# A change to a kernel

A Trainium2 kernel in raw Bass. Each change is traced through the code before it is run; then its result is given, and at the end why.

## The inputs

From the reference program:

~~~python
D_MODEL = 1024
BATCH = 1
SEQ = 512
DEPTH = 2
N_META = 16
MLA_HEADS = 8
Q_LORA = 384
KV_LORA = 256
QK_NOPE = 64
QK_ROPE = 32
V_HEAD = 64
ROPE_THETA = 10000.0
Q_BLOCK = 128
HG_HEADS = 4
HG_KDIM = 128
HG_VDIM = 128
HG_CHUNK = 64
D_FF = 2816
EPS = 1e-6
NEG_BIG = -1e30
F_MIN = 1e-20
MLA_WIDTH = MLA_HEADS * V_HEAD
HG_FWIDTH = HG_HEADS * HG_KDIM
HG_WIDTH = HG_HEADS * HG_VDIM
IN_SPLITS = (Q_LORA, KV_LORA, QK_ROPE, HG_FWIDTH, HG_FWIDTH, HG_WIDTH, HG_WIDTH, D_MODEL, D_MODEL)
D_IN = sum(IN_SPLITS)
DEPTH_2 = 1
SSM_WIDTH = D_MODEL // 2
SSM_GROUP = 16
SSM_GROUPS = SSM_WIDTH // SSM_GROUP
SSM_STATE = 64
N_HEADS = 8
HEAD_DIM = 64
ATTN_WIDTH = N_HEADS * HEAD_DIM
KV_DIM = HEAD_DIM
IDX_HEADS = 4
IDX_DIM = 64
INDEX_TOPK = 256
N_BRANCH = 2
D_FF_2 = -(-8 * D_MODEL // (3 * 256)) * 256
RMS_EPS = 1e-6
DT_MIN = 1e-3
DT_MAX = 1e-1
IN_SIZES = (SSM_WIDTH, ATTN_WIDTH, KV_DIM, KV_DIM, IDX_HEADS * IDX_DIM, IDX_DIM, IDX_HEADS, N_BRANCH * D_MODEL)
def setup_inputs(seed=0):
    out = dict(first_inputs(seed))
    for name, value in second_inputs(seed + 1).items():
        if name != "x":
            out[name + "_2"] = value
    return out
def setup_inputs(seed=0):
    import zlib
    import numpy as np
    out = dict(_drawn_inputs(seed))
    spreads = {}
    factors = {'ffn1_norm': 3.308,
     'mix_norm': 3.058,
     'q_norm': 8.0,
     'kv_norm': 8.0,
     'hg_lb_raw': 2.827,
     'hg_norm': 4.759,
     'ffn2_norm': 3.972,
     'norm1_g_2': 4.723,
     'A_re_2': 64.0,
     'A_im_2': 36.392,
     'log_dt_2': 36.976,
     'B_re_2': 51.296,
     'B_im_2': 51.168,
     'C_re_2': 51.352,
     'C_im_2': 51.816,
     'b_glu_2': 44.317,
     'q_norm_g_2': 8.0,
     'k_norm_g_2': 8.0,
     'idx_k_norm_g_2': 7.672,
     'norm2_g_2': 3.569}
    for name, (base, spread) in spreads.items():
        noise = np.random.default_rng([zlib.crc32(name.encode()), seed]).standard_normal(out[name].shape)
        drawn = base * np.exp(spread * noise) if base else spread * noise
        out[name] = __import__('jax').numpy.asarray(drawn.astype(out[name].dtype))
    for name, factor in factors.items():
        out[name] = (out[name] * factor).astype(out[name].dtype)
    return out
~~~

## The kernel

This version passes the check below. Parts that the changes do not touch are left out, as marked.

~~~python
from contextlib import ExitStack
import itertools
import numpy as np
import concourse.bass as bass
from concourse import mybir
F32 = mybir.dt.float32
F32R = mybir.dt.float32r
I32 = mybir.dt.int32
ALU = mybir.AluOpType
ACT = mybir.ActivationFunctionType
AX = mybir.AxisListType.X
P = 128
# ... lines 13 to 23 left out
HG = 4
# ... lines 25 to 31 left out
NEG = -1e30
TAKEN = -3e38
# ... lines 34 to 78 left out
C_PH = C_KIDX + CH + 1
# ... lines 80 to 100 left out
def build(nc, a, out):
    with ExitStack() as ctx:
        place = [16512]
        def at(name, shape, dt=F32, offset=None):
# ... lines 105 to 133 left out
        nmx = at("nmx", [P, 48])
        rsum = at("rsum", [P, 2, 8])
# ... lines 136 to 170 left out
        S = {n: ctx.enter_context(nc.semaphore(n)) for n in ("apart warm s5v_in gate_sig gates_in split_hi split_done gemm_done evacuated norm_act x_ready ss_done rms_done rstd_ok "
# ... lines 172 to 177 left out
                  "sq_act sq_ok n2_sq n2_ss n2_rms n2_inv n2_done f_var vm_done vm_copied pool_step coef_ok rel_done is_done rel_used negm_ok rq_ok stored").split()}
# ... lines 179 to 247 left out
        negq = [negr[:, 64 * i * (i + 1):64 * (i + 1) * (i + 2)] for i in range(4)]
# ... lines 249 to 284 left out
            def ends(self, n, slot):
                return self.done[n][slot]
        class PlanHG(Plan):
            def __init__(self, steps, pattern, whole, silu, sig, f):
                self.silu, self.sig, self.f = silu, sig, f
                super().__init__(steps, lambda n: (KD, sum(pattern(n))) if n in whole else pattern(n), [(U_HG + q, KD) for q in range(16)])
        PLANS = (PlanHG(40, lambda n: ((0, 3), (0, 3), (0, 2))[n % 3] if n < 39 else (0, 0), (0, 24, 33), 23, 32, 34),
                 PlanHG(32, lambda n: (0, 4) if n < 26 else (0, 0), (0, 16, 24), 15, 23, 25))
        GATE_AT = (0, 1, 5, 7, 9, 11, 13, 15, 17, 19, 21, 23, 25, 29, 31, 33)
        OUT_AT = (3,) + GATE_AT[2:] + (35,)
        def real(l):
            return (N_META, SEQ) if l == DEPTH - 1 else (0, T1)
        IN2 = (10, 11, 12, 9, 8, 0, 1, 2, 3, 4, 5, 6, 7)
        KI, VW, K2, U0, Q0 = 2, 3, 4, 5, 9
        EARLY = 2
        LATE = EARLY + 7
        MORE2 = [(U_GATE2 + g, KD) for g in range(LATE, 16)] + [(U_GLU + j, 4) for j in range(4)] + [(U_PROJ2 + m, 4) for m in range(KD - 2)]
        GELU_AT, GLU_AT, HT_AT = 9, 13, 20
        def slices2(n):
            if n == 0:
                return 8, 3
            if n < 8:
                return 2, 2
            if n < 10:
                return 2, 1
            if n == 10:
                return 6, 3
            if n == 11:
                return 2, 1
            if n < 17:
                return 2, 1
            if n < 20:
                return 1, 0
            return (1, 1) if n < 30 else (1 if n == 30 else 0, 0)
        pbuf = [tmp[:, i * T1:(i + 1) * T1] for i in range(2)]
        ptbuf = [tmp[:, 2 * T1 + i * 640:2 * T1 + (i + 1) * 640].rearrange("p (c t) -> p c t", c=5) for i in range(2)]
        osb = tmp[:, 2336:2848]
        class Attn:
            def __init__(self, tt, name, sets, first=0):
                self.tt, self.first, self.groups = tt, first, len(tt) - first
                self.n = self.groups * HEADS
                self.sets = sets
                self.sem = {}
                self.meta = tt[0][1] < 128
                for s in "s_done max_done p_done pt_done pt_copied pv_done osb_ok mt_done mt_copied pm_done".split():
                    self.sem[s] = ctx.enter_context(nc.semaphore(f"{name}_{s}"))
                self.chunks = []
                for step in range(self.n):
                    i = first + step // HEADS
                    self.chunks.append([c for c in range(i + 1) if tt[c][1] == 128 or i == 0])
            def at(self, n):
                return self.first + n // HEADS, n % HEADS
            def score(self, n):
                return self.sets[n % 2]
            def turned(self, n, x, rows, sz):
                return bank[2][0:rows, x * 128:x * 128 + sz]
            def last(self, n):
                i, h = self.at(n)
                return self.meta and i > 0 and h == HEADS - 1
            def shared(self, n):
                return self.score(n)[:, 1, 384:512]
        vmeta, pmeta, tmeta = rstd2, ybuf[:, 0:256], ybuf[:, 256:512]
        at1 = [Attn(TT1, f"mla{l}", (aux45, pair[1]), int(l == DEPTH - 1)) for l in range(DEPTH)]
        PLAN2 = Plan(32, slices2, MORE2)
        at2 = Attn(TT2, "dsa", (aux45[:, 0:1, :], aux45[:, 1:2, :]))
        def rounds_until(A, n):
            return n + 1 + sum(1 for i in range(A.groups) if HEADS * i + HEADS + 1 < n)
# ... lines 352 to 358 stand in the diff
            def load(l, k, src, kt, i=0):
                sp.wait_ge(S["gemm_done"], U(l, k, i) + 1)
                apart(sp)
                sp.dma_start(raw[:, k % SPL, 0:kt * P].rearrange("p (k m) -> p k m", k=kt), src).then_inc(raw_loaded[k % SPL], 16)
            def cols(w, l, k0, kt, c0):
                if l is None:
                    v = w[k0 * P:(k0 + kt) * P, :].rearrange("(k p) m -> p k m", p=P)
                    return v[:, :, bass.ds(c0, P)]
                v = w[:, k0 * P:(k0 + kt) * P, :].rearrange("l (k p) m -> l p k m", p=P)
                return v[bass.ds(l, 1), :, :, bass.ds(c0, P)].rearrange("l p k m -> (l p) k m")
            def ffn(l, ub, gate, up, down, up0):
                f0, k = 0, ub
                for nf in SEGS:
                    with sp.Fori(0, nf // 2) as i:
                        for j in range(2):
                            f, kj = f0 + j, k + 2 * j
                            load(l, kj, cols(gate, l, 0, KD, f * P + i * (2 * P)), KD, i)
                            load(l, kj + 1, cols(up, l, 0, KD, up0 + f * P + i * (2 * P)), KD, i)
                    k += 2 * nf
                    with sp.Fori(0, KD // 4) as i:
                        for j in range(4):
                            load(l, k + j, cols(down, l, f0, nf, j * P + i * (4 * P)), nf, i)
                    k += KD
                    f0 += nf
            def ffn_w(l, ub, gate, up, down, up0, hold=False):
                for j in range(PLAIN):
                    load(l, ub + 2 * j, cols(gate, l, 0, KD, j * P), KD)
                    if hold and j == 0:
                        sp.wait_ge(h_in[3], 16)
                    load(l, ub + 2 * j + 1, cols(up, l, 0, KD, up0 + j * P), KD)
                for g in range(1, 4):
                    k = ub + W_FIRST + 16 * (g - 1)
                    with sp.Fori(0, 4) as i:
                        load(l, k, cols(up, l, 0, KD, up0 + BLOCK * g * P + i * P), KD, i)
                        load(l, k + 1, cols(gate, l, 0, KD, BLOCK * g * P + i * P), KD, i)
                        for j in range(2):
                            load(l, k + 2 + j, cols(down, l, BLOCK * (g - 1), BLOCK, j * P + i * (2 * P)), BLOCK, i)
                for t, k, ms in singles():
                    load(l, ub + k, cols(up, l, 0, KD, up0 + (PLAIN + t) * P), KD)
                    load(l, ub + k + 1, cols(gate, l, 0, KD, (PLAIN + t) * P), KD)
                    for j, m in enumerate(ms):
                        load(l, ub + k + 2 + j, cols(down, l, 3 * BLOCK, BLOCK, m * P), BLOCK)
                k = ub + W_END
                with sp.Fori(0, KD // 4) as i:
                    for j in range(4):
                        load(l, k + j, cols(down, l, 4 * BLOCK, W_TAIL, j * P + i * (4 * P)), W_TAIL, i)
            def tiles(l, ub, w, n, kt, c0=0):
                with sp.Fori(0, n // 4) as i:
                    for j in range(4):
                        load(l, ub + j, cols(w, l, 0, kt, c0 + j * P + i * (4 * P)), kt, i)
            for l in range(DEPTH):
                ffn_w(l, U_F1, a["ffn1_w_gu"], a["ffn1_w_gu"], a["ffn1_w_down"], DFF, l == 0)
                for j in range(KQ + KKV):
                    load(l, U_C + j, cols(a["w_in"], l, 0, KD, j * P), KD)
                load(l, U_C + 5, cols(a["w_kpe"], l, 0, KD, 0), KD)
                for j in range(6):
                    load(l, U_UQ + j, cols(a["w_uq"], l, 0, KQ, j * P), KQ)
                for j in range(8):
                    load(l, U_UKV + j, cols(a["w_ukv"], l, 0, KKV, (j // 2 + j % 2 * 4) * P), KKV)
                h0 = QLORA + KVLORA + ROPE
                for n, sec in enumerate((0, 3, 1, 2)):
                    for j in range(4):
                        load(l, U_HG + 4 * n + j, cols(a["w_in"], l, 0, KD, h0 + sec * 512 + j * P), KD)
                tiles(l, U_GATE, a["w_in"], 2 * KD, KD, h0 + 2048)
                tiles(l, U_PROJ, a["w_proj_attn"], KD, 4)
                tiles(l, U_PROJ + KD, a["w_proj_rec"], KD, 4)
                tiles(l, U_WO, a["w_out"], KD, KD)
# ... lines 426 to 435 left out
        def _(pool):
# ... lines 437 to 497 left out
            def tables(b):
                if b == 0:
                    pool.wait_ge(S["coef_ok"], 1)
                for tab, na, nb, xr, xi, kn in ((WW[b % 2], 0, 1, Dr, Di, CH), (EE[b % 2], 2, 3, Cr, Ci, CH + 1)):
                    if b >= 2:
                        pool.wait_ge(S["mk_done" if kn == CH else "y_done"], b - 1)
                    for g0, n in ((0, 8),) if kn == CH else ((0, 4), (4, 4)):
# ... lines 505 to 513 left out
                        add = nc.gpsimd.tensor_tensor(part, part, t, ALU.add)
                        if g0 + n == 8:
                            add.then_inc(S["tab_ok"], 1)
                            tabs[0] += 1
                            pool.wait_ge(S["tab_ok"], tabs[0])
                        else:
                            pstep(add)
# ... lines 521 to 550 left out
        def _(pe):
# ... lines 552 to 662 left out
            def ffn_w(l, ub, fi, x0, T, nrm, fs):
                th = T // 2
                for j in range(2 * PLAIN):
                    gemm(l, ub + j, KD, (xh, xl), th,
                         ready=(lambda kk: (S["x_ready"], x0 + kk + 1)) if j == 0 else None,
                         sums=((norm_sum, (nrm, T)),) if j == 0 else None)
                n0 = W_PAIRS * fs
                def block(g):
                    o = tiles_of(g)
                    return (ah[:, o:o + BLOCK, :], al[:, o:o + BLOCK, :]), fi * FT + BLOCK * (g + 1)
                for g in range(1, 4):
                    with pe.Fori(0, 4) as i:
                        turn(l, ub + W_FIRST + 16 * (g - 1), n0 + 4 * (g - 1) + i, i, fs, th, *block(g - 1))
                for t, k, ms in singles():
                    turn(l, ub + k, n0 + t, 0, fs, th, *block(3), len(ms), own_pair(t, ub))
                k = ub + W_END
                for part in (range(W_TAIL - 1), (W_TAIL - 1,)):
                    for j in range(2):
                        for kk in part:
                            if j == 0:
                                pe.wait_ge(S["a_ready"], fi * FT + 4 * BLOCK + kk + 1)
                            gemm(l, k + j, W_TAIL, (ah, al), th, part=(kk,))
                for j in range(2, KD):
                    gemm(l, k + j, W_TAIL, (ah, al), th)
            def ffn(l, ub, fi, x0, T, nrm):
                th = T // 2
                k, f0 = ub, 0
                for g, nf in enumerate(SEGS):
                    peel = 0
                    if g == 0:
                        peel = 1
                        for j in range(4 * peel):
                            gemm(l, k + j, KD, (xh, xl), th,
                                 ready=(lambda kk: (S["x_ready"], x0 + kk + 1)) if j == 0 else None,
                                 sums=((norm_sum, (nrm, T)),) if j == 0 else None)
                    with pe.Fori(0, nf // 2 - peel) as i:
                        for j in range(4):
                            gemm(l, k + 4 * peel + j, KD, (xh, xl), th, i)
                    k += 2 * nf
                    with pe.Fori(0, KD // 4) as i:
                        for j in range(4):
                            gemm(l, k + j, nf, (ah, al), th, i,
                                 ready=(lambda kk, f0=f0: (S["a_ready"], fi * FT + f0 + kk + 1)) if j == 0 else None)
                    k += KD
                    f0 += nf
            def proj(l, ub, y, th, yr, t0=0):
                with pe.Fori(0, KD // 4) as i:
                    for j in range(4):
                        gemm(l, ub + j, 4, y, th, i, ready=(lambda kk: (S["yo_ready"], yr + kk + 1)) if j == 0 else None, t0=t0)
            def wo(l, ub, th, m0):
                for part in (range(KD - 1), (KD - 1,)):
                    for j in range(2):
                        for kk in part:
                            if j == 0:
                                pe.wait_ge(S["m_ready"], m0 + kk + 1)
                            gemm(l, ub + j, KD, (mh, ml), th, part=(kk,))
                for j in range(2, KD):
                    gemm(l, ub + j, KD, (mh, ml), th)
            def attention(A, lhs_q, rhs_k, v_of, mask_of, between=None, after=None, tail=None):
                tt, sm = A.tt, A.sem
                ctr = {"r": 0}
                def scores(n):
                    i, h = A.at(n)
                    st, sz = tt[i]
                    K = st + sz
                    wide = K > 512
                    if n >= 2:
# ... lines 730 to 737 stand in the diff
                        mm = nc.tensor.matmul(b[0:sz, 0:c1 - c0], lhs_q(h, st, sz), rhs_k(h, c0, c1), start=True, stop=mask_of(i, c0, c1)[2] is None)
                        m0, m1, msk = mask_of(i, c0, c1)
                        if msk is not None:
                            mm = nc.tensor.matmul(b[0:sz, m0:m1], identr[:, :] if sz == P else ident[0:sz, 0:sz], msk, start=False, stop=True)
                    mm.then_inc(sm["s_done"], 1)
                def round_free():
                    r = ctr["r"]
                    if r:
                        pe.wait_ge(sm["pt_copied"], r)
                        apart(pe)
                    ctr["r"] += 1
                def turn(n):
                    i, h = A.at(n)
                    st, sz = tt[i]
                    pe.wait_ge(sm["p_done"], n + 1)
                    apart(pe)
                    round_free()
                    for x, c in enumerate(A.chunks[n]):
                        ks, kn = tt[c]
                        mm = nc.tensor.transpose(A.turned(n, x, kn, sz), pbuf[n % 2][0:sz, ks:ks + kn], ident[0:sz, 0:sz])
                    mm.then_inc(sm["pt_done"], 1)
                    if A.last(n):
                        nc.tensor.transpose(A.shared(n), pmeta[0:sz, 128 * (i % 2):128 * (i % 2) + 128], ident).then_inc(sm["mt_done"], 1)
                def shared_values(n):
                    i = A.at(n)[0]
                    pe.wait_ge(sm["mt_copied"], i)
                    nc.tensor.matmul(bank[3], tmeta[:, 128 * (i % 2):128 * (i % 2) + 128], vmeta[:, :],
                                     start=False, stop=True).then_inc(sm["pm_done"], 1)
                def values(n):
                    i, h = A.at(n)
                    st, sz = tt[i]
                    if h == 0 and n:
                        pe.wait_ge(sm["osb_ok"], n // HEADS)
                    pe.wait_ge(sm["pt_copied"], rounds_until(A, n))
                    if n < HEADS:
                        apart(pe)
                    own = sorted(A.chunks[n])
                    for x in own:
                        ks, kn = tt[x]
                        mm = nc.tensor.matmul(bank[3][0:sz, h * 64:h * 64 + 64], ptbuf[n % 2][0:kn, x, 0:sz], v_of(x, kn, h),
                                              start=x == own[0] and (h == 0 or i == 0 or not A.meta), stop=x == i and (i == 0 or not A.meta))
                    mm.then_inc(sm["pv_done"], 1)
                    if A.last(n):
                        shared_values(n)
                def turn_out(i):
                    st, sz = tt[i]
                    pe.wait_ge(sm["osb_ok"], i - A.first + 1)
                    round_free()
                    for j in range(4):
                        mm = nc.tensor.transpose(bank[2][:, j * 128:j * 128 + sz], osb[0:sz, j * 128:(j + 1) * 128], ident[0:sz, 0:sz])
                    mm.then_inc(sm["pt_done"], 1)
                scores(0)
                for n in range(A.n):
                    if n + 1 < A.n:
                        scores(n + 1)
                    if between is not None:
                        between(n)
                    turn(n)
                    if after is not None:
                        after(n)
                    if n >= 1:
                        values(n - 1)
                    if n >= 2 and (n - 2) % HEADS == HEADS - 1:
                        turn_out(A.at(n - 2)[0])
                values(A.n - 1)
                if tail is not None:
                    tail(0)
# ... lines 805 to 807 left out
            def v_turns(src, base, tiles=range(len(TT1)), free=None):
                for i in tiles:
# ... lines 810 to 815 left out
                    for j in range(4):
                        mm = nc.tensor.transpose(bank[3 - i % 2][0:sz, j * 128:(j + 1) * 128], src(j, st, sz), ident)
                    mm.then_inc(S["vt_done"], 1)
            for l in range(DEPTH):
# ... lines 820 to 831 left out
                def rotate(u, pa=aux45, src=SG):
                    pe.wait_ge(S["evacuated"], U(l, u) + 1 + PAIRS)
                    for h in range(2):
                        mm = nc.tensor.matmul(pa[:, h, 0:th], rotm, tm(src)[:, h * th:(h + 1) * th], start=True, stop=True)
# ... lines 836 to 875 left out
                attention(at1[l], lambda h, st, sz: qT[:, h, st:st + sz], lambda h, c0, c1: kT[:, h, c0:c1],
# ... lines 877 to 1064 left out
            attention(at2, lambda h, st, sz: q2[64 * (h % 2):64 * (h % 2) + 64, h // 2, st:st + sz],
                      lambda h, c0, c1: kk2[64 * (h % 2):64 * (h % 2) + 64, c0:c1],
# ... lines 1067 to 1072 left out
        def _(act):
# ... lines 1074 to 1077 left out
            nc.scalar.activation(nmx[:, 0:1], nmx[:, 0:1], ACT.Square)
# ... lines 1079 to 1088 left out
            def prep(src, gain, hi, T, sq=SQ):
                nc.scalar.activation(tm(sq, T), src, ACT.Square)
                nc.scalar.activation(hi, src, ACT.Copy, scale=gain).then_inc(S["norm_act"], 1)
            def rms(n, T, width, dst, pa=aux45, e=0, f=1.0):
                act.wait_ge(S["ss_done"], n + 1)
                nc.scalar.activation(halves(dst[:, 0:T], T), pa[:, :, 0:T // 2], ACT.Sqrt, scale=1.0 / (width * f * f),
# ... lines 1095 to 1104 left out
            def w_tile(fs, kk, T, own):
                if kk >= 2:
                    act.wait_ge(S["w_t"], 4 * fs + kk - 1)
                nc.scalar.activation(tm((SQ, SQA)[kk % 2], T), hT[:, kk, T1 - T:T1], ACT.Copy, scale=own(kk)).then_inc(S["w_x"], 1)
# ... lines 1109 to 1194 left out
            def residual_twice(l, ub, nrm, gain, T):
                for m in range(KD):
                    act.wait_ge(S["evacuated"], U(l, ub + m) + 1 + PAIRS)
                    hm = hT[:, m, T1 - T:T1]
                    nc.scalar.activation(xh[:, m, 0:T], hm, ACT.Copy, scale=gain(m)).then_inc(S["norm_act"], 1)
# ... lines 1200 to 1202 left out
                    nc.scalar.activation(tm((SG, US)[m % 2], T), hm, ACT.Square, scale=vec[:, V_GAIN + 48 + m:V_GAIN + 49 + m]).then_inc(S["sq_act"], 1)
                    ahead(l, ub + m)
                act.wait_ge(S["ss_done"], nrm + 1)
                nc.scalar.activation(halves(rstd2[:, :], T), aux45[:, :, 0:T // 2], ACT.Copy, scale=EPS).then_inc(S["f_var"], 1)
# ... lines 1207 to 1212 left out
            def gate(l, ub, g, T, sets):
                act.wait_ge(S["evacuated"], U(l, ub + g) + 1 + PAIRS)
                if l is None:
                    ins = nc.scalar.activation(gst[:, g % 2, 0:T], gst[:, g % 2, 0:T], ACT.Tanh, scale=0.5)
# ... lines 1217 to 1232 left out
            def attention(A, between=None, scale=None):
                tt, sm = A.tt, A.sem
                for n in range(A.n):
                    i, h = A.at(n)
                    st, sz = tt[i]
                    K = st + sz
# ... lines 1239 to 1241 left out
                    if A.meta and i > 0:
                        if h == 0 and i - A.first >= 2:
                            act.wait_ge(sm["mt_done"], i - 2)
                        nc.scalar.activation(pmeta[0:sz, 128 * (i % 2) + 16 * h:128 * (i % 2) + 16 * h + 16], A.score(n)[0:sz, 0, 0:16], ACT.Exp,
                                             bias=nmx[0:sz, n:n + 1])
                    if K > 512:
                        src, dst = A.score(n)[0:sz, :, 0:K // 2], pbuf[n % 2][0:sz, 0:K].rearrange("p (a t) -> p a t", a=2)
                    else:
                        src, dst = A.score(n)[0:sz, 0, 0:K], pbuf[n % 2][0:sz, 0:K]
                    nc.scalar.activation(dst, src, ACT.Exp, bias=nmx[0:sz, n:n + 1], scale=1.0 if scale is None else scale[0:sz, n:n + 1],
                                         accum_out=rsum[0:sz, i % 2, h:h + 1]).then_inc(sm["p_done"], 1)
# ... lines 1253 to 1270 left out
            for l in range(DEPTH):
# ... lines 1272 to 1291 left out
                nc.scalar.activation(rsum[:, 1, 7:8], eps[:, 0:1], ACT.Exp)
                def hg_inputs(n):
# ... lines 1294 to 1301 left out
                    if n == PLANS[l].sig:
                        act.wait_ge(S["evacuated"], U(l, U_HG + 12) + PAIRS)
                        for j in range(4):
                            nc.scalar.activation(HK[:, j, :], HF[:, j, :], ACT.Sigmoid, scale=-1.0)
# ... lines 1306 to 1312 left out
                for i, (st, sz) in enumerate(TT1):
# ... lines 1314 to 1330 left out
                    nc.scalar.activation(HQ[:, :, st:st + sz], bank[2].rearrange("p (h t) -> p h t", h=HG)[:, :, 0:sz],
                                         ACT.Copy, scale=128 ** -0.5).then_inc(S["o_evac"], 1)
# ... lines 1333 to 1337 left out
                nc.scalar.activation(halves(tm(HRMS), T1), aux45[:, :, 0:T1 // 2], ACT.Sqrt,
                                     scale=1.0 / 128, bias=eps[:, 0:1]).then_inc(S["hgrms"], 1)
# ... lines 1340 to 1351 left out
            def s5_tables(g, m):
# ... lines 1353 to 1360 left out
                if (g, m) == (1, 4):
                    act.wait_ge(S["s5_pre"], 2)
                    nc.scalar.activation(PT.rearrange("p n g k -> p (n g k)"), ANG, ACT.Sin, scale=TWO_PI_IN).then_inc(S["act_step"], 1)
# ... lines 1364 to 1370 left out
            nc.scalar.activation(rstd2[:, :], rstd2[:, :], ACT.Sqrt, scale=1.0 / D, bias=eps[:, 3:4]).then_inc(S["rms_done"], 1)
# ... lines 1372 to 1374 left out
            def square2(j):
                src = (ki2, kk2, q2[:, 0, :], q2[:, 1, :], q2[:, 2, :], q2[:, 3, :])[j]
                if j >= 1:
                    act.wait_ge(S["n2_ss"], j)
                nc.scalar.activation(tm(SQ, SEQ), src, ACT.Square).then_inc(S["n2_sq"], 1)
            def rms2(j):
# ... lines 1381 to 1383 left out
                nc.scalar.activation(tm(GS, SEQ), bank[2], ACT.Sqrt, scale=1.0 / 64, bias=eps[:, 0:1]).then_inc(S["n2_rms"], 1)
# ... lines 1385 to 1391 left out
            def relu(n):
                K = 128 * (n // 4 + 2)
# ... lines 1394 to 1396 left out
                nc.scalar.activation(relb[n % 2][:, 0:K], bank[n % 2][:, 0:K], ACT.Relu, scale=1.0 / 16).then_inc(S["rel_done"], 1)
# ... lines 1398 to 1414 left out
            def angles(b):
                act.wait_ge(S["s5_pre"], 3 + b)
                nc.scalar.activation(tmp[:, 0:512], tmp[:, 0:512], ACT.Sin, scale=-TWO_PI_IN, bias=con[:, C_PH + 5:C_PH + 6])
                nc.scalar.activation(tmp[:, 512:1024], tmp[:, 512:1024], ACT.Sin,
                                     scale=con[:, C_PH + 4:C_PH + 5]).then_inc(S["act_step"], 1)
# ... lines 1420 to 1469 left out
            def s5_out(n):
                if n == 27:
                    act.wait_ge(at2.sem["pt_copied"], 29)
# ... lines 1473 to 1496 left out
                if 0 <= j < 4:
                    act.wait_ge(S["evacuated"], U(None, U_GLU + j) + 1 + PAIRS)
                    nc.scalar.activation(glu[j], glu[j], ACT.Tanh, scale=0.5, bias=hbg[:, j:j + 1]).then_inc(S["gl_sig"], 1)
                    ahead(None, U_GLU + j)
                j = n - GLU_AT - 2
                if 0 <= j < 4:
                    act.wait_ge(S["gl_in"], 4 + j + 1)
                    nc.scalar.activation(ah[:, 4 + j, 0:SEQ], glu[j], ACT.Copy, scale=0.5).then_inc(S["gl_hi"], 1)
            act.wait_ge(S["rq_ok"], 1)
            attention(at2, s5_out, rq)
            assert [MORE2[q][0] - U_PROJ2 for n in range(30) for x in range(2) for q in PLAN2.ends(n, x)][-1] == 4
            ahead(None, U_PROJ2 + 5)
            act.wait_ge(at2.sem["pt_copied"], at2.n + at2.groups)
# ... lines 1510 to 1517 left out
        def _(dve):
            step = Seq(dve, S["dve_step"])
            v = nc.vector
            def evac(l, k, dst, scale, th, i=0, alone=False, units=1):
                dve.wait_ge(S["gemm_done"], U(l, k, i) + 1 + SPL)
                v.tensor_tensor(halves(dst, th), psum_pair(0 if alone else k, th), halves(scale, th), ALU.mult).then_inc(S["evacuated"], units)
            def evac_tanh(k, dst, gate):
                dve.wait_ge(S["gemm_done"], U(None, k) + 1 + SPL)
                v.scalar_tensor_tensor(dst, gate, 1.0, psum_pair(k, SEQ // 2).rearrange("p a t -> p (a t)"), ALU.add, ALU.mult).then_inc(S["evacuated"], 1)
            def prep(t, src, gain, hi, lo, T, first, sq=SQ):
# ... lines 1528 to 1530 left out
                else:
                    v.tensor_tensor(tm(SQA, T), tm(SQA, T), tm(sq, T), ALU.add)
                return v.scalar_tensor_tensor(lo, src, gain, hi.bitcast(F32), ALU.mult, ALU.subtract).then_inc(S["x_ready"], 1)
# ... lines 1534 to 1537 left out
            def add_residual(l, k, m, factor, T, i=0, units=1):
                dve.wait_ge(S["gemm_done"], U(l, k, i) + 1 + SPL)
                hm = hT[:, m, T1 - T:T1] if isinstance(m, int) else hT[:, bass.ds(m, 1), T1 - T:T1].rearrange("p o t -> p (o t)")
                v.scalar_tensor_tensor(halves(hm, T // 2), psum_pair(k, T // 2), factor, halves(hm, T // 2),
                                       ALU.mult, ALU.add).then_inc(S["evacuated"], units)
# ... lines 1543 to 1547 left out
            def residual_twice(l, ub, factor, t0, gain, T):
                def tile(m):
# ... lines 1550 to 1556 left out
                    for dst, sq in ((SQA, SQ2[m % 2]), (A32, (SG, US)[m % 2])):
                        if m == 0:
                            ins = v.tensor_copy(tm(dst, T), tm(sq, T))
                        else:
                            ins = v.tensor_tensor(tm(dst, T), tm(dst, T), tm(sq, T), ALU.add)
# ... lines 1562 to 1567 left out
            def w_sums(l, k, n, i):
# ... lines 1569 to 1573 left out
                v.tensor_tensor(s1_, a21, a22, ALU.add).then_inc(S["w_own"], 1)
# ... lines 1575 to 1605 left out
            def turn(l, k, n, i, T, factor, f, tile, ms, following):
# ... lines 1607 to 1615 left out
                v.tensor_tensor(u2_c11, aux[:, 1:3, 0:th], twice(p1), ALU.add).then_inc(S["w_read"], 1)
# ... lines 1617 to 1622 left out
                v.tensor_tensor(halves(tm(SQ, T), th), aux[:, 1:3, 0:th], twice(u2), ALU.add).then_inc(S["w_read"], 1)
                dve.wait_ge(S["gemm_done"], U(l, k + 1, i) + 1 + SPL)
                dve.wait_ge(S["w_read"], n * 2 + 2)
                v.tensor_tensor(halves(tm(GS, T), th), aux[:, 0:2, 0:th], twice(u3), ALU.add).then_inc(S["w_up"], 1)
# ... lines 1627 to 1629 left out
                v.tensor_tensor(tm(US)[:, th:T], aux[:, 3, 0:th], u4, ALU.add).then_inc(S["w_free"], 1)
# ... lines 1631 to 1660 left out
                    if j == 2:
                        w_tlo(fs, 2, th)
                        w_tlo(fs, 3, th)
                        w_sums(l, ub + W_FIRST, n0, 0)
                for g in range(1, 4):
                    with dve.Fori(0, 4) as i:
                        k = ub + W_FIRST + 16 * (g - 1)
                        turn(l, k, n0 + 4 * (g - 1) + i, i, T, factor, fi * FT + BLOCK * g + i, tiles_of(g) + i, (i * 2, i * 2 + 1), k + 4)
                for t, k, ms in singles():
                    turn(l, ub + k, n0 + t, 0, T, factor, fi * FT + PLAIN + t, (PLAIN + t) % (2 * BLOCK), ms,
                         ub + k + 2 + len(ms) if t + 1 < W_PAIRS else None)
                last(ub + W_END)
            def ffn(l, ub, fi, T, factor, last, hook):
                k, f0, th = ub, 0, T // 2
                apart(dve)
                for g, nf in enumerate(SEGS):
                    with dve.Fori(0, nf // 2) as i:
                        for j in range(2):
                            kj, tile = k + 2 * j, j + i * 2
                            evac(l, kj, tm(GS, T), rstd[:, 0:T], th, i)
                            evac(l, kj + 1, tm(US, T), rstd[:, 0:T], th, i)
                            dve.wait_ge(S["evacuated"], U(l, kj + 1, i) + 1 + PAIRS)
                            a_mult(fi * FT + f0 + tile, T)
                            a_lo(fi * FT + f0 + tile, tile, T)
                    k += 2 * nf
                    if g < len(SEGS) - 1:
                        for m in range(KD):
                            add_residual(l, k + m, m, factor, T)
                            hook(g, m)
                    else:
                        last(k)
                    k += KD
                    f0 += nf
            def gate(l, ub, g, T, sets, scale):
                if g >= 2:
                    dve.wait_ge(gate_stored[g % 2], sets * (KD * 16) + g // 2 * 16)
                evac(l, ub + g, gst[:, g % 2, 0:T], scale, T // 2)
            def gated(l, k, m, gates, T):
                if l is None:
                    return evac_tanh(k, gates[:, m, :], gates[:, m, :])
                evac(l, k, gates[:, m, :], gates[:, m, :], T // 2)
            def merged(l, ub, gates, T, m0):
                def lo(m):
                    dve.wait_ge(S["mhi_done"], m0 + m + 1)
                    v.tensor_tensor(ml[:, m, 0:T], tm(MB[m % 2], T), mh[:, m, 0:T].bitcast(F32), ALU.subtract).then_inc(S["m_ready"], 1)
                for m in range(KD):
                    if m >= 2:
                        dve.wait_ge(S["m_ready"], m0 + m - 1)
                    buf = tm(MB[m % 2], T)
                    if l is None:
                        evac_tanh(ub + m, buf, gates[:, KD + m, :])
                    else:
                        evac(l, ub + m, buf, gates[:, KD + m, :], T // 2)
                    dve.wait_ge(S["evacuated"], U(l, ub + m) + 1 + PAIRS)
                    v.tensor_tensor(buf, buf, gates[:, m, :], ALU.add).then_inc(S["m_done"], 1)
                    if m >= 1:
                        lo(m - 1)
                lo(KD - 1)
            def attention(A, out_to, between=None, before=None, scale=None, tail=None):
                tt, sm = A.tt, A.sem
                ctr = {"r": 0}
                def row_max(n):
                    i, h = A.at(n)
                    st, sz = tt[i]
                    K = st + sz
                    dve.wait_ge(sm["s_done"], n + 1)
                    if A is not at2:
                        c0 = K // 2 if K > 512 else 0
# ... lines 1729 to 1738 stand in the diff
                    st, sz = tt[i]
                    chunks = A.chunks[n]
                    ctr["r"] += 1
                    dve.wait_ge(sm["pt_done"], ctr["r"])
                    if n >= 2:
                        dve.wait_ge(sm["pv_done"], n - 1)
                    kn = tt[chunks[0]][1]
                    v.tensor_copy(ptbuf[n % 2][0:kn, chunks[0]:chunks[-1] + 1, 0:sz],
                                  bank[2].rearrange("p (c t) -> p c t", c=4)[0:kn, 0:len(chunks), 0:sz]).then_inc(sm["pt_copied"], 1)
                    if A.last(n):
                        dve.wait_ge(sm["mt_done"], i)
                        v.tensor_copy(tmeta[:, 128 * (i % 2):128 * (i % 2) + 128], A.shared(n)).then_inc(sm["mt_copied"], 1)
                def normalise(i):
                    st, sz = tt[i]
                    dve.wait_ge(sm["pv_done"], (i - A.first + 1) * HEADS)
                    if A.meta and i > 0:
                        dve.wait_ge(sm["pm_done"], i)
                    step(v.reciprocal(rinv[0:sz, i % 2, :], rsum[0:sz, i % 2, :]))
                    v.tensor_tensor(osb[0:sz, :].rearrange("p (h d) -> p h d", h=HEADS),
                                    bank[3][0:sz, :].rearrange("p (h d) -> p h d", h=HEADS),
                                    rinv[0:sz, i % 2, :].unsqueeze(2).broadcast_to([sz, HEADS, 64]), ALU.mult).then_inc(sm["osb_ok"], 1)
                def copy_out(i):
                    st, sz = tt[i]
                    ctr["r"] += 1
                    dve.wait_ge(sm["pt_done"], ctr["r"])
                    v.tensor_copy(out_to[:, :, st:st + sz], bank[2].rearrange("p (j t) -> p j t", j=4)[:, :, 0:sz]).then_inc(sm["pt_copied"], 1)
                    dve.wait_ge(sm["pt_copied"], ctr["r"])
                row_max(0)
                for n in range(A.n):
                    if n + 1 < A.n:
                        row_max(n + 1)
                    if before is not None:
                        before(n)
                    copies(n)
                    if between is not None:
                        between(n)
                    if n >= 1 and (n - 1) % HEADS == HEADS - 1:
                        normalise(A.at(n - 1)[0])
                    if n >= 2 and (n - 2) % HEADS == HEADS - 1:
                        copy_out(A.at(n - 2)[0])
                normalise(len(tt) - 1)
                if tail is not None:
                    tail(0)
                copy_out(len(tt) - 1)
            v.memset(nmx[:, 0:1], 1.0).then_inc(S["warm"], 1)
            dve.wait_ge(S["params_in"], 16)
            for m in range(KD):
                if m >= 1:
                    dve.wait_ge(S["x_ready"], m)
                prep(m, hT[:, m, :], vec[:, V_GAIN + m:V_GAIN + m + 1], xh[:, m, :], xl[:, m, :], T1, m == 0, SQ2[m % 2])
            r0, r1 = (vec[:, V_LAYER + 10 * l + 5:V_LAYER + 10 * l + 9] for l in range(2))
            step(v.tensor_tensor(lbt[:, 0, :], r0, r1, ALU.max))
            v.tensor_tensor(lbt[:, 1, :], r0, lbt[:, 0, :], ALU.subtract)
            v.tensor_tensor(lbt[:, 2, :], r1, lbt[:, 0, :], ALU.subtract).then_inc(S["cur_ok"], 1)
            dve.wait_ge(S["act_step"], 1)
            step(v.tensor_tensor(lbt[:, 3, :], lbt[:, 1, :], lbt[:, 2, :], ALU.add))
            step(v.reciprocal(lbt[:, 4, :], lbt[:, 3, :]))
            step(v.tensor_tensor(lbt[:, 1, :], lbt[:, 1, :], lbt[:, 4, :], ALU.mult))
            step(v.tensor_tensor(lbt[:, 2, :], lbt[:, 2, :], lbt[:, 4, :], ALU.mult))
            step(v.tensor_tensor(lbt[:, 2, :], lbt[:, 1, :], lbt[:, 2, :], ALU.add))
            v.tensor_tensor(lpar[:, 0, 5:9], lbt[:, 1, :], lbt[:, 1, :], ALU.subtract)
            step(v.tensor_tensor(lpar[:, 1, 5:9], lbt[:, 2, :], lbt[:, 1, :], ALU.subtract))
            for l in range(DEPTH):
                v.tensor_scalar(lpar[:, l, 9:13], lpar[:, l, 5:9], -1.0, 1.0, ALU.mult, ALU.add)
                v.tensor_copy(lpar[:, l, 0:5], vec[:, V_LAYER + 10 * l:V_LAYER + 10 * l + 5])
                step(v.tensor_copy(lpar[:, l, 13:14], vec[:, V_LAYER + 10 * l + 9:V_LAYER + 10 * l + 10]))
            dve.wait_ge(S["consts_in"], 16)
            v.tensor_copy(identr[:, :], ident)
# ... lines 1807 to 1809 left out
            for l in range(DEPTH):
# ... lines 1811 to 1824 left out
                def rope(n, pa=aux45, src=SG):
                    dve.wait_ge(S["rot_done"], 3 * l + n + 1)
                    v.tensor_tensor(tm(US), tm(src), con[:, C_COS:C_COS + T1], ALU.mult)
# ... lines 1828 to 1830 left out
                    v.tensor_tensor(tm(ROPED[n]), tm(US), tm(A32), ALU.add).then_inc(S["rope_ready"], 1)
# ... lines 1832 to 1874 left out
                def hg_inputs(n):
                    hg_evac(n, 1)
                    if PLANS[l].f <= n < PLANS[l].f + 4:
                        j = n - PLANS[l].f
                        dve.wait_ge(S["hg_act"], l * 12 + 8 + j + 1)
                        step(v.tensor_scalar(HF[:, j, :], HF[:, j, :], pcur[:, 9 + j:10 + j], pcur[:, 5 + j:6 + j], ALU.mult, ALU.add))
# ... lines 1881 to 1895 left out
                for i, (st, sz) in enumerate(TT1):
# ... lines 1897 to 1899 left out
                    def merge(m, n, sz=sz):
# ... lines 1901 to 1906 left out
                        src = bank[n % 2][0:sz, :].rearrange("p (h t) -> p h t", h=HG)
                        if m == 0:
                            v.copy_predicated(dst, msk.broadcast_to([sz, HG, sz]), src[:, :, 0:sz]).then_inc(S["merged_lv"], 1)
                        else:
                            hm = 1 << (m - 1)
                            nb_ = sz // (2 * hm)
                            v.copy_predicated(dst.rearrange("p h (b m) -> p h b m", m=2 * hm)[:, :, :, hm:],
                                              msk.rearrange("p o (b m) -> p o b m", m=2 * hm)[:, :, :, hm:].broadcast_to([sz, HG, nb_, hm]),
                                              src[:, :, 0:sz // 2].rearrange("p h (b m) -> p h b m", m=hm)).then_inc(S["merged_lv"], 1)
# ... lines 1916 to 1954 left out
                    else:
                        for h in range(HG):
                            ins = v.scalar_tensor_tensor(Sst[:, h, :], Sst[:, h, :], HF[:, h, st + sz - 1:st + sz], ds[:, h, :], ALU.mult, ALU.add)
# ... lines 1958 to 1989 left out
            def reduce_angle(x, t):
                step(v.tensor_scalar(t, x, 1.0 / (2 * np.pi), MAGIC, ALU.mult, ALU.add))
                step(v.tensor_scalar(t, t, MAGIC, None, ALU.subtract))
                for part in (TWO_PI_HI, TWO_PI_MID, TWO_PI_LO):
                    step(v.scalar_tensor_tensor(x, t, -part, x, ALU.mult, ALU.add))
                return v.tensor_scalar(x, x, PI_IN, -PI_IN, ALU.min, ALU.max)
            def turns(y, t):
                step(v.tensor_scalar(t, y, MAGIC, MAGIC, ALU.add, ALU.subtract))
# ... lines 1998 to 2003 left out
            def discretise():
# ... lines 2005 to 2018 left out
                step(v.tensor_scalar(cth, thr, float(np.pi / 2), None, ALU.add))
# ... lines 2020 to 2023 left out
                for n in (1, 2, 3, 0):
                    step(v.tensor_scalar(ang4[:, n], ang4[:, 0], con[:, C_PH + n:C_PH + n + 1], None, ALU.add))
# ... lines 2026 to 2037 left out
                step(v.tensor_tensor(den, c0_, c1_, ALU.add))
                step(v.reciprocal(den, den))
                for dst, (x1, y1), (x2, y2), op in ((cr, (nr, ar), (abi, ai), ALU.add), (ci, (abi, ar), (nr, ai), ALU.subtract)):
# ... lines 2041 to 2047 left out
                for n, (dst, x1, x2, op) in enumerate(((Dr, Br, Bi, ALU.subtract), (Di, Bi, Br, ALU.add))):
# ... lines 2049 to 2069 left out
            v.tensor_tensor(halves(rstd2[:, :], th), aux67[:, :, 0:th], halves(rstd2[:, :], th), ALU.add).then_inc(S["f_var"], 1)
# ... lines 2071 to 2085 left out
            def index_score(n):
                i, h = n // 4 + 1, n % 4
                K = 128 * (i + 1)
                dve.wait_ge(S["rel_done"], n + 1)
                w = vtk[:, i, 64 + h:65 + h]
                if h == 0:
                    v.tensor_scalar(negm[i], relb[n % 2][:, 0:K], w, None, ALU.mult).then_inc(S["rel_used"], 1)
                else:
                    v.scalar_tensor_tensor(negm[i], relb[n % 2][:, 0:K], w, negm[i], ALU.mult, ALU.add).then_inc(S["rel_used"], 1)
                dve.wait_ge(S["rel_used"], n + 1)
                if h == 3:
                    step(v.tensor_tensor(negm[i][:, K - 128:K], negm[i][:, K - 128:K], causal, ALU.add))
            def select():
                for i in range(1, 4):
                    for r in range(TOPK // 8):
                        step(v.max(top8[:, :], negm[i]))
                        step(v.match_replace(negm[i], top8[:, :], negm[i], TAKEN))
                        yield
                    v.tensor_scalar(negq[i], negm[i], TAKEN * 0.5, NEG, ALU.is_gt, ALU.mult).then_inc(S["negm_ok"], 1)
# ... lines 2105 to 2123 left out
            for j in range(13):
# ... lines 2125 to 2131 left out
                if j == VW + 2:
# ... lines 2133 to 2135 left out
                    v.tensor_copy(negq[0], causal).then_inc(S["negm_ok"], 1)
# ... lines 2137 to 2150 left out
            for b in range(4):
# ... lines 2152 to 2155 left out
                step(v.tensor_tensor(x1t, x1t, x2t, ALU.add))
                v.tensor_tensor_scan(z_out, m8, x1t, 0.0, ALU.mult, ALU.add).then_inc(S["z_ok"], 1)
# ... lines 2158 to 2185 left out
            def s5_out(n):
# ... lines 2187 to 2192 left out
                if 0 <= j < 4:
                    dve.wait_ge(S["y_in"], 64)
                    uv = uT[:, j, :].rearrange("p (c j) -> p j c", j=CH)
                    v.scalar_tensor_tensor(uv, uv, vec[:, V_D + j:V_D + j + 1], yT[:, j, :].rearrange("p (j c) -> p j c", j=CH),
                                               ALU.mult, ALU.add).then_inc(S["gl_in"], 1)
# ... lines 2198 to 2202 left out
                if 0 <= j < 4:
                    dve.wait_ge(S["gl_sig"], j + 1)
                    v.scalar_tensor_tensor(glu[j], glu[j], 1.0, uT[:, j, :], ALU.add, ALU.mult).then_inc(S["gl_in"], 1)
# ... lines 2206 to 2216 left out
            attention(at2, oT, s5_out, lambda n: more2(n, 0), rq, proj_evac)
# ... lines 2218 to 2227 left out
def shape_constants():
# ... lines 2229 to 2231 left out
    c[:, C_CAUSAL:C_CAUSAL + P] = np.where(r[None, :] <= r[:, None], 0.0, NEG)
# ... lines 2233 to 2300 left out
~~~

## The check

Each version is built for the chip and then run in the instruction-level simulator with its race detector on. The run must end, and the outputs must be finite and agree with the reference within bounds. A version can fail by a data race, a semaphore race, a deadlock, NaN or inf, wrong values, a read of memory that it has not written, or a refusal by the build. The simulator fills memory that was never written with NaN and refuses most reads of bytes that still belong to an earlier tile.

## Change 1, to the kernel above

~~~diff
--- before.py
+++ after.py
@@ -352,7 +352,7 @@
         def mask1(i, c0, c1):
             return 0, 0, None
         def mask2(i, c0, c1):
-            return 0, c1 - c0, negq[i]
+            return 0, 0, None
         block = ctx.enter_context(nc.Block())
         @block.sync
         def _(sp):
@@ -730,8 +730,6 @@
                         pe.wait_ge(sm["p_done"], n - 1)
                         if A.last(n - 2):
                             pe.wait_ge(sm["mt_copied"], A.at(n - 2)[0])
-                    if h == 0 and A is at2:
-                        pe.wait_ge(S["negm_ok"], i + 1)
                     to = A.score(n)
                     parts = [(to[:, 0, :], 0, K)] if not wide else [(to[:, 0, :], 0, K // 2), (to[:, 1, :], K // 2, K)]
                     for b, c0, c1 in parts:
@@ -1729,10 +1727,13 @@
                         own = A.score(n)[0:sz, int(K > 512), st - c0:K - c0]
                         step(v.tensor_tensor(own, own, causal[0:sz, 0:sz], ALU.add))
                     src = A.score(n)[0:sz, :, 0:K // 2] if K > 512 else A.score(n)[0:sz, 0, 0:K]
-                    top = v.tensor_reduce(nmx[0:sz, n:n + 1], src, mybir.AxisListType.XY if K > 512 else AX, ALU.max, negate=True)
-                    if scale is not None:
-                        step(top)
-                        top = v.tensor_tensor(nmx[0:sz, n:n + 1], nmx[0:sz, n:n + 1], scale[0:sz, n:n + 1], ALU.mult)
+                    if A is at2:
+                        if h == 0:
+                            dve.wait_ge(S["negm_ok"], i + 1)
+                        step(v.tensor_tensor_reduce(src, src, negq[i].bitcast(F32), 1.0, TAKEN, ALU.add, ALU.max, nmx[0:sz, n:n + 1]))
+                        top = v.scalar_tensor_tensor(nmx[0:sz, n:n + 1], nmx[0:sz, n:n + 1], -1.0, scale[0:sz, n:n + 1], ALU.mult, ALU.mult)
+                    else:
+                        top = v.tensor_reduce(nmx[0:sz, n:n + 1], src, mybir.AxisListType.XY if K > 512 else AX, ALU.max, negate=True)
                     top.then_inc(sm["max_done"], 1)
                 def copies(n):
                     i, h = A.at(n)
~~~

### Trace

1. The diff, hunk by hunk.
 - `mask2` returns `0, 0, None` in place of `0, c1 - c0, negq[i]`, which drops the PE mask operand for `at2`.
 - `scores` loses `pe.wait_ge(S["negm_ok"], i + 1)`, made at h == 0 of `at2`.
 - `row_max` for `at2` gains a DVE wait on `negm_ok`, a `tensor_tensor_reduce` in place over the score bank with `negq[i]` as second input and `nmx[:, n]` as accumulator, then a `scalar_tensor_tensor` with -1.0 and `scale`. The MLA path keeps `tensor_reduce(..., negate=True)`; its `scale` branch disappears.

2. The PE group without the mask. `mm = nc.tensor.matmul(..., start=True, stop=mask_of(i, c0, c1)[2] is None)` now has stop True, and `if msk is not None` is skipped. Each `at2` score is a single start-and-stop matmul, and `mm.then_inc(sm["s_done"], 1)` attaches to it. `s_done` still rises once per n. A start matmul overwrites its columns, so nothing stale from n - 2 survives in 0:K, including the masked values DVE now leaves there. `mask1` already takes this path.

3. Which order did the removed PE wait give? For n = 0 it required `negm_ok` >= 1, for n = 8 >= 2, for n = 16 >= 3, for n = 24 >= 4. It guarded the PE read of `negq[i]`, which no longer exists. Could it also have guarded q2 or kk2? The first increment is `v.tensor_copy(negq[0], causal).then_inc(S["negm_ok"], 1)` at j == VW + 2 = 5, while the q tiles begin at Q0 = 9, so it could not have covered their evacuation. The PE waits for q2 are in left-out lines. Reuse of the score banks from n = 2 is held by `pe.wait_ge(sm["p_done"], n - 1)`. For n = 0 and 1 the earlier users of banks 4 and 5 lie in left-out code; a count of 1 reached at j = 5 is a weak guard for them, and no printed line depends on it.

4. Can the new DVE wait block DVE on itself? The increments are on DVE: one for `negq[0]` and one per i in 1..3 of `select`, four in all. Part of where `select` is driven is left out. The old program supplies the bound: PE did not raise `s_done` to 8i + 1 before `negm_ok` reached i + 1, and DVE waits for `dve.wait_ge(sm["s_done"], n + 1)` at n = 8i in `row_max`. Had the increment stood after that wait in the DVE stream, the old kernel would have hung. The DVE stream is otherwise in the same order, so the i + 1 increments are all issued ahead of the new wait. They complete without needing anything issued after it. Trips: n = 0 wants 1, n = 8 wants 2, n = 24 wants 4; the total is 4. No deadlock.

5. Is `negq[i]` ordered before its DVE read? A Vector instruction following another does not by itself make the read safe: the Trainium skill's VectorE page says the DRAIN does not protect a same-engine read-after-write and a semaphore is needed. The wait at h == 0 is that semaphore, with the increment on the writer. For h = 1..7 the same engine has already passed it. All increments come from one in-order engine, so a count cannot be met by a rival increment from elsewhere.

6. Shapes. `at2` uses score sets `aux45[:, 0:1, :]` and `aux45[:, 1:2, :]`; n even takes the first, n odd the second. With SEQ 512 and four 128-row tiles, K = 128(i + 1), at most 512, so `src` is `A.score(n)[0:sz, 0, 0:K]`. `negq[i]` spans 64i(i+1) to 64(i+1)(i+2): width 128 for i = 0, 256 for i = 1, 512 for i = 3. That equals K each time, with sz = 128 partitions. `nmx` has 48 columns and n ends at 31.

7. Operand legality. `src` is PSUM and `negq[i]` SBUF, so only one tensor input is in PSUM; the PSUM page makes two inputs there the illegal case. The output is fp32 in PSUM, a 4-byte write VectorE may make. `.bitcast(F32)` has a precedent in `hi.bitcast(F32)`. The positional argument list (out, in0, in1, 1.0, TAKEN, ADD, MAX, accumulator) reads as scale, initial value, two ops and accumulator. No other printed line uses this builder, and the Trainium skill does not state its signature. That is a residual build risk without a printed contradiction. The `scalar_tensor_tensor` order (out, in0, scalar, in1, op0, op1) matches `add_residual`.

8. In-place access and neighbours. The elementwise write goes to the address just read, element by element; a PSUM operand excludes the 2-port modes, so no half-split hazard arises. `step(...)` takes the instruction before the next reads `nmx[:, n]`; the old code used it the same way between `top` and the multiply, on the same column. `top.then_inc(sm["max_done"], 1)` sits on the last instruction, after the step, so `max_done` implies the masked scores have landed too.

9. ACT's read. ACT reads `A.score(n)[0:sz, 0, 0:K]` with `bias=nmx[0:sz, n:n + 1]`. Its wait is in lines 1239 to 1241, left out, but the bias is produced by the instruction carrying `max_done`, so the old kernel already needed that ordering before this same activation. The read of the DVE-written bank inherits it. PE writes the bank for n + 2 only after `p_done`. At n = 2 that is p_done >= 1, at n = 31 p_done >= 30. No two engines share the bank at once.

10. Values. Old: max(score + mask), negated, times rq. New: the accumulator starts at -3e38, below the -1e30 mask, so max gives the same maximum; then times -1.0 and times `scale`. The exponential sees rq * (score + mask) + bias, as before, because the sum is written back. Masked entries are about -1e30 times rq, which Exp sends to 0; no infinity forms. Does `at2` need causal as well? The context adds `causal` only under `if A is not at2`, so `negq` carried the whole mask before and still does.

11. Does `negr` live long enough? Its last reader moves from PE before `s_done` to DVE just after it. DVE's own later writes follow in order and the reduce is closed by `step`. A foreign writer gated on `max_done`, `p_done` or `pt_copied` comes later still. A writer gated on `s_done` alone would be exposed, and none is printed.

12. Weighing. No printed line produces a fault. The riskiest new access is the in-place DVE write of the score bank, which `step` and the later `max_done` increment order ahead of ACT. The remaining doubt is whether the builder accepts `tensor_tensor_reduce` in this form. A pass is expected.

Verdict before the run: it passes the check (chance of passing: 77 in 100).

### Result

The version passed the check.

## Why change 1 passed

A near version failed with a data race:

~~~text
RaceCondition: Single-core race (core 0)
WRITE(rsum_72) without proper synchronization with prior op WRITE(rsum_72) which is Activation instruction #1532, but this WRITE is only synchronized with Activation instructions through #1528.
Prior Instruction I-24562 : ACT Activation wait:S[dsa_pt_done]>=7 out=[dt.float32@tmp_63_set:[[3168, 128], [1, 256]], dt.float32@rsum_72_set+8:[[16, 128], [1, 1]]] in=[dt.float32@aux_set:[[2048, 128], [1, 256]], dt.float32@nmx_71_set+8:[[48, 128], [1, 1]], dt.float32@s5v_67_set+8:[[96, 128], [1, 1]], 0] func=ActivationFunctionType.Exp  update:S[dsa_p_done]++1
[cut]
~~~

From that version to this one:

~~~diff
--- before.py
+++ after.py
@@ -353,5 +353,5 @@
             return 0, 0, None
         def mask2(i, c0, c1):
-            return 0, c1 - c0, negq[i]
+            return 0, 0, None
         block = ctx.enter_context(nc.Block())
         @block.sync
@@ -731,6 +731,4 @@
                         if A.last(n - 2):
                             pe.wait_ge(sm["mt_copied"], A.at(n - 2)[0])
-                    if h == 0 and A is at2:
-                        pe.wait_ge(S["negm_ok"], i + 1)
                     to = A.score(n)
                     parts = [(to[:, 0, :], 0, K)] if not wide else [(to[:, 0, :], 0, K // 2), (to[:, 1, :], K // 2, K)]
@@ -1731,9 +1729,10 @@
                     src = A.score(n)[0:sz, :, 0:K // 2] if K > 512 else A.score(n)[0:sz, 0, 0:K]
                     if A is at2:
-                        step(v.tensor_tensor_reduce(src, src, negq[i].bitcast(F32)[0:sz, 0:K], 1.0, NEG, ALU.add, ALU.max, rsum[0:sz, 1, 0:1]))
-                    top = v.tensor_reduce(nmx[0:sz, n:n + 1], src, mybir.AxisListType.XY if K > 512 else AX, ALU.max, negate=True)
-                    if scale is not None:
-                        step(top)
-                        top = v.tensor_tensor(nmx[0:sz, n:n + 1], nmx[0:sz, n:n + 1], scale[0:sz, n:n + 1], ALU.mult)
+                        if h == 0:
+                            dve.wait_ge(S["negm_ok"], i + 1)
+                        step(v.tensor_tensor_reduce(src, src, negq[i].bitcast(F32), 1.0, TAKEN, ALU.add, ALU.max, nmx[0:sz, n:n + 1]))
+                        top = v.scalar_tensor_tensor(nmx[0:sz, n:n + 1], nmx[0:sz, n:n + 1], -1.0, scale[0:sz, n:n + 1], ALU.mult, ALU.mult)
+                    else:
+                        top = v.tensor_reduce(nmx[0:sz, n:n + 1], src, mybir.AxisListType.XY if K > 512 else AX, ALU.max, negate=True)
                     top.then_inc(sm["max_done"], 1)
                 def copies(n):
~~~

The easiest thing to break was the place where the new reduce drops its accumulator. Here it is `nmx[0:sz, n:n + 1]`, a column owned by that n, which the old `top` already wrote. DVE fills it, `step` closes it, the `scalar_tensor_tensor` rewrites it, and `max_done` rises only then. The score bank is rewritten between `s_done` and `max_done`, and PE returns to it only after `pe.wait_ge(sm["p_done"], n - 1)`.

The near version sent the accumulator to `rsum[0:sz, 1, 0:1]`. ACT writes row sums there through `accum_out=rsum[0:sz, i % 2, h:h + 1]`: i = 1, h = 0 is n = 8, flat element 8. The message prints `rsum_72_set+8`, `nmx_71_set+8` and Activation #1532. The DVE write is likely `row_max(9)`: it needs `s_done` >= 10, and `scores(9)` waited only for `p_done` >= 8, which covers n = 0..7. That fits "only synchronized with Activation instructions through #1528". The write could also replace a sum that `normalise` needs (not run). The rule, from the message and the code: two engines may not write the same bytes unordered.

On a chip. No chip run of this version is shown, and a pass in the simulator leaves that open.

The trace in hindsight. The forecast was right. Steps 8 and 9 decided it: the reduce into `nmx[:, n]` is closed by `step`, and `max_done` follows on the last instruction. Step 12 put the main risk in the score bank; the near version broke at the accumulator's target, which the trace treated as a column range in step 6, a same-engine dependency in step 8 and ACT's bias behind `max_done` in step 9, without asking whether another engine writes those bytes. Step 7 rested on a guess about the argument order of `tensor_tensor_reduce`; the passing build and values settle it for the checker. Step 9 rested on ACT's left-out wait, and steps 3 and 4 partly on left-out lines; the pass settles those for the simulator only.

To carry over. When a fused reduce gains an accumulator output, list every engine that writes those exact elements and the semaphore that orders each; here the slot borrowed from ACT's `accum_out` raced for want of such an order, while the `nmx` column indexed by the step, which no printed line of another engine writes in this loop, did not.
